# A change to a kernel

A Trainium2 kernel in raw Bass. Each change is traced through the code before it is run; then its result is given, and at the end why.

## The inputs

From the reference program:

~~~python
D_MODEL = 1024
BATCH = 1
SEQ = 1024
DEPTH = 1
CHUNK = 64
N_META = 16
N_SB_HEADS = 8
SB_HEAD_DIM = 64
SB_WIDTH = N_SB_HEADS * SB_HEAD_DIM
CONV_CHANNELS = 512
CONV_KERNEL = 31
MIX_WIDTH = SB_WIDTH + CONV_CHANNELS
IN_COLS = 3 * SB_WIDTH + 2 * CONV_CHANNELS
D_FF = ((8 * D_MODEL // 3 + 255) // 256) * 256
QUERY_BLOCK = 128
EPS = 1e-6
kernel_name = "hybrid_stickbreak_conformer_conv_block"
_drawn_inputs = setup_inputs
def setup_inputs(seed: int = 0) -> dict:
    key = jax.random.key(seed)
    ks = jax.random.split(key, 16)
    f32 = jnp.float32
    nrm = lambda k, shape, s: jax.random.normal(k, shape, f32) * s
    return {
        "x": jax.random.normal(ks[0], (BATCH, SEQ, D_MODEL), f32),
        "meta_tokens": nrm(ks[1], (N_META, D_MODEL), 1.0),
        "mix_norm_g": 1.0 + nrm(ks[2], (DEPTH, D_MODEL), 0.02),
        "w_in": nrm(ks[3], (DEPTH, D_MODEL, IN_COLS), D_MODEL ** -0.5),
        "conv_dw_w": nrm(ks[4], (DEPTH, CONV_KERNEL, CONV_CHANNELS), CONV_KERNEL ** -0.5),
        "conv_dw_b": nrm(ks[5], (DEPTH, CONV_CHANNELS), 0.02),
        "conv_ln_g": 1.0 + nrm(ks[6], (DEPTH, CONV_CHANNELS), 0.02),
        "conv_ln_b": nrm(ks[7], (DEPTH, CONV_CHANNELS), 0.02),
        "w_out": nrm(ks[8], (DEPTH, MIX_WIDTH, D_MODEL), MIX_WIDTH ** -0.5),
        "ffn_norm_g": 1.0 + nrm(ks[9], (DEPTH, D_MODEL), 0.02),
        "w_gate": nrm(ks[10], (DEPTH, D_MODEL, D_FF), D_MODEL ** -0.5),
        "w_up": nrm(ks[11], (DEPTH, D_MODEL, D_FF), D_MODEL ** -0.5),
        "w_down": nrm(ks[12], (DEPTH, D_FF, D_MODEL), D_FF ** -0.5),
        "final_norm_g": 1.0 + nrm(ks[13], (D_MODEL,), 0.02),
    }
def setup_inputs(seed=0):
    import zlib
    import numpy as np
    out = dict(_drawn_inputs(seed))
    spreads = {}
    factors = {'mix_norm_g': 4.137,
     'conv_dw_b': 3.813,
     'conv_ln_g': 15.863,
     'conv_ln_b': 36.056,
     'ffn_norm_g': 4.37,
     'final_norm_g': 20.543}
    for name, (base, spread) in spreads.items():
        noise = np.random.default_rng([zlib.crc32(name.encode()), seed]).standard_normal(out[name].shape)
        drawn = base * np.exp(spread * noise) if base else spread * noise
        out[name] = __import__('jax').numpy.asarray(drawn.astype(out[name].dtype))
    for name, factor in factors.items():
        out[name] = (out[name] * factor).astype(out[name].dtype)
    return out
~~~

## The kernel

This version passes the check below. Parts that the changes do not touch are left out, as marked.

~~~python
import math
from contextlib import ExitStack
import concourse.bass as bass
from concourse import mybir
F32 = mybir.dt.float32
F32R = mybir.dt.float32r
BF16 = mybir.dt.bfloat16
ALU = mybir.AluOpType
ACT = mybir.ActivationFunctionType
P = 128
BANK = 512
PASSES = ((0, 0), (0, 1), (1, 0))
def hybrid_block(nc, x, meta_tokens, mix_norm_g, w_in, conv_dw_w, conv_dw_b, conv_ln_g, conv_ln_b,
                 w_out, ffn_norm_g, w_gate, w_up, w_down, final_norm_g, out, v_dram):
    D = x.shape[2]
    L = x.shape[1]
    META = meta_tokens.shape[0]
    T = META + L
    KD = D // P
    KH = KD // 2
    TILES = L // P
    CONV_K, CH = conv_dw_w.shape[1], conv_dw_w.shape[2]
# ... lines 23 to 25 left out
    DH = 64
    PAIRS = SB // (2 * DH)
    KB = T // P + 1
    PAD = CONV_K - 1 - META
    FRONT = P - META
    SCALE = 1.0 / math.sqrt(DH)
    BUFS = 5
# ... lines 33 to 40 left out
    W3 = 2 * (-(-T // 6))
    ALL_TOKENS = [(g * W3, min(W3, T - g * W3)) for g in range(3)]
    OUT_TOKENS = [(META + g * BANK, BANK) for g in range(L // BANK)]
    UNITS = [(0, 1), (0, 2), (0, 0), (1, 0), (0, 7), (1, 1), (1, 7), (1, 2),
             (0, 6), (0, 3), (1, 6), (1, 3), (0, 5), (0, 4), (1, 5), (1, 4)]
    assert sorted(UNITS) == [(h, i) for h in range(2) for i in range(TILES)]
    def width(i):
        return META + P * (i + 1)
# ... lines 49 to 58 left out
        for _, i in UNITS:
            c.append(c[-1] + len(f(i)))
        return c
    CZ, CT = counted(z_chunks), counted(t_banks)
    NZ, NT, NU, NG = CZ[-1], CT[-1], len(UNITS), 2
# ... lines 64 to 75 left out
    NP = CONV_K + 3
    ctx = ExitStack()
    with ctx:
        def sem(name):
            return ctx.enter_context(nc.semaphore(name))
        def region(name, size, *stages):
            found = []
            for tensors in stages:
                with ExitStack() as stack:
                    for n, shape, dt in tensors:
                        found.append(stack.enter_context(nc.sbuf_tensor(n, shape, dt)))
            ctx.enter_context(nc.sbuf_tensor(name, [P, size], F32))
            return found
        HL = L // 2
        (hn_hi, hn_lo, wo_lo, wo_hi, wo_raw, t_hi, t_lo, ost, gfb) = region(
            "region1", 2 * KD * T,
            [("hn_hi", [P, KD, T], F32R), ("hn_lo", [P, KD, T], F32R)],
            [("wo_lo", [P, KD, D], F32R), ("wo_hi", [P, KD, D], F32R)],
            [("wo_raw", [P, KD, D], F32)],
            [("t_hi", [P, 4, KH, HL], F32R), ("t_lo", [P, 4, KH, HL], F32R)],
            [("ost", [P, 2, D], F32), ("gfb", [P, D], F32)])
        (xin, xnorm, g1b, v_stage, qst, kd, wbeta, gq, w_t, vs, b0_hi, b0_lo, b1_hi, b1_lo, hn2f,
         skip_1, act_lo, wd_hi, wd_lo, act_hi, skip_2, act_f, skip_3, wd_f) = region(
            "region2", 5 * KD * HL,
            [("xin", [P, 2, D], F32), ("xnorm", [P, 2, D], F32), ("g1b", [P, D], F32),
             ("v_stage", [P, 2, SB], F32)],
            [("qst", [P, 2, L], F32R), ("kd", [P, 2, 2, T], F32R), ("wbeta", [P, BUFS, KB * P], F32),
             ("gq", [P, BUFS, T], F32), ("w_t", [P, 4, 4, P], F32), ("vs", [P, KB, P], F32)],
            [("b0_hi", [P, KD, HL], F32R), ("b0_lo", [P, KD, HL], F32R), ("b1_hi", [P, KH, HL], F32R),
             ("b1_lo", [P, KH, HL], F32R), ("hn2f", [P, 2, KD, HL], F32)],
            [("skip_1", [P, 3 * KD * HL], F32), ("act_lo", [P, 2, L], F32R), ("wd_hi", [P, 2, D], F32R),
             ("wd_lo", [P, 2, D], F32R), ("act_hi", [P, 2, L], F32R)],
            [("skip_2", [P, 3 * KD * HL], F32), ("act_f", [P, 2, L], F32), ("skip_3", [P, 2 * D], F32),
             ("wd_f", [P, 2, D], F32)])
        (wv_hi, wv_lo, mix) = region(
            "region3", KD * L,
            [("wv_hi", [P, KD, SB], F32R), ("wv_lo", [P, KD, SB], F32R)],
            [("mix", [P, TILES, KD, P], F32)])
        (wp_hi, wp_lo, ms_hi, ms_lo, xn2, g2b, wb_hi, wb_lo, sil, skip_4, wb_f) = region(
            "region4", 4 * KD * P,
            [("wp_hi", [P, 2, KD, P], F32R), ("wp_lo", [P, 2, KD, P], F32R)],
            [("ms_hi", [P, 2, 4, P], F32R), ("ms_lo", [P, 2, 4, P], F32R), ("xn2", [P, D], F32),
# ... lines 118 to 127 stand in the diff
            return ctx.enter_context(nc.sbuf_tensor(name, shape, dt))
        raw = keep("raw", [P, 2, KD * P], F32)
        ones = keep("ones", [P, 1], F32)
        zeros = keep("zeros", [P, 1], F32)
        ident = keep("ident", [P, P], F32)
# ... lines 133 to 139 stand in the diff
        rstd = keep("rstd", [P, 3 * (TILES + 1)], F32)
        bn6 = keep("bn6", [P, 6], F32)
        bn2 = keep("bn2", [P, 2 * TILES], F32)
        ln_var = keep("ln_var", [P, TILES], F32)
        ln_rstd = keep("ln_rstd", [P, TILES], F32)
        ps = ctx.enter_context(nc.psum_tensor("ps", [P, 8, BANK], F32))
        PJ, Z, TB, PV = 0, 2, 4, 6
# ... lines 147 to 149 left out
        def w_hi_of(n):
            return slot_of(wa_hi, wb_hi, n)
        def w_lo_of(n):
            return slot_of(wa_lo, wb_lo, n)
        def w_f_of(n):
            return slot_of(wa_f, wb_f, n)
# ... lines 156 to 158 left out
        par_loaded, g1_loaded, g2_loaded, gf_loaded = sem("par_loaded"), sem("g1_loaded"), sem("g2_loaded"), sem("gf_loaded")
        x_loaded = [sem("x_loaded0"), sem("x_loaded1")]
        consts, par_t, par_ready = sem("consts"), sem("par_t"), sem("par_ready")
        x_sumsq, x_var, x_rstd, xn_ready = sem("x_sumsq"), sem("x_var"), sem("x_rstd"), sem("xn_ready")
        xt_ready, xhi_ready, xlo_ready = sem("xt_ready"), sem("xhi_ready"), sem("xlo_ready")
        raw_loaded = [sem("raw_loaded0"), sem("raw_loaded1")]
        whi_done, wlo_done = sem("whi_done"), sem("wlo_done")
        v_ready, v_copied = sem("v_ready"), sem("v_copied")
        v_stored = [sem("v_stored0"), sem("v_stored1")]
# ... lines 168 to 174 stand in the diff
        ln_back, ln_silu, ms_hi_s, ms_lo_s, ms_used = sem("ln_back"), sem("ln_silu"), sem("ms_hi_s"), sem("ms_lo_s"), sem("ms_used")
        wo_loaded = [sem(f"wo_loaded{n}") for n in range(4)]
        wo_hi_s, wo_lo_s = sem("wo_hi_s"), sem("wo_lo_s")
        wo_ready, h_ready = sem("wo_ready"), sem("h_ready")
        xres_loaded = [sem("xres_loaded0"), sem("xres_loaded1")]
        h_sumsq, h_var, h_rstd, hn_ready = sem("h_sumsq"), sem("h_var"), sem("h_rstd"), sem("hn_ready")
        ht_ready, hf_ready, hhi_ready, hlo_ready = sem("ht_ready"), sem("hf_ready"), sem("hhi_ready"), sem("hlo_ready")
        t_summed, thi_ready, tlo_ready = sem("t_summed"), sem("thi_ready"), sem("tlo_ready")
        fw_loaded, fu_loaded, s_summed, fhi_done, flo_done = sem("fw_loaded"), sem("fu_loaded"), sem("s_summed"), sem("fhi_done"), sem("flo_done")
        wd_loaded, dhi_done, dlo_done = sem("wd_loaded"), sem("dhi_done"), sem("dlo_done")
        p_ready, c_copied, c_added = sem("p_ready"), sem("c_copied"), sem("c_added")
        silu_done, prod_done = sem("silu_done"), sem("prod_done")
        act_hi_s, act_lo_s, d_ready, d_added = sem("act_hi_s"), sem("act_lo_s"), sem("d_ready"), sem("d_added")
        o_sumsq, o_var, o_rstd, o_ready = sem("o_sumsq"), sem("o_var"), sem("o_rstd"), sem("o_ready")
        o_stored = [sem("o_stored0"), sem("o_stored1")]
        def past(n):
            return n + 1
        WO_AT = 6
        AHEAD = BUFS - 1
        HELD_BACK = 2
# ... lines 195 to 199 left out
        def pj_bank(kind, g):
            return PJ + GROUPS.index((kind, g)) % 2
# ... lines 202 to 210 left out
        def freed(kind, g, p):
            if kind == "cg":
                return pj_free_act, BY_ACT.index((kind, g, p)) + 1
            return pj_free_dve, BY_DVE.index((kind, g, p)) + 1
# ... lines 215 to 270 left out
        def _(sp):
            def load_x(t):
                if t >= 2:
                    sp.wait_ge(xn_ready, t - 1)
                if t == 0:
                    sp.dma_start(xin[0:META, 0, :], meta_tokens).then_inc(x_loaded[0], 16)
                else:
                    sp.dma_start(xin[:, t % 2, :], x[0, (t - 1) * P:t * P, :]).then_inc(x_loaded[t % 2], 16)
            def load_chunk(j, dst, src, slot=None):
                sp.wait_ge(wlo_done, j - 1)
                sp.dma_start(dst, src).then_inc(raw_loaded[slot], 16)
            def tile_of(slot):
                return raw[:, slot, :].rearrange("p (k c) -> p k c", k=KD)
            def load_tile(j, slot, src_t, col):
                load_chunk(j, tile_of(slot), src_t[:, :, bass.ds(col, P)], slot)
            load_x(0)
            load_x(1)
            sp.dma_start(g1b[:, :], mix_norm_g[0].partition_broadcast(P)).then_inc(g1_loaded, 16)
            for j in range(4):
                if j < 2:
                    sp.dma_start(raw[:, j, :].rearrange("p (k c) -> p k c", k=2),
# ... lines 292 to 296 left out
            sp.dma_start(par_nat[0:CONV_K, :], conv_dw_w[0]).then_inc(par_loaded, 16)
            for n, v in enumerate((conv_dw_b, conv_ln_g, conv_ln_b)):
                sp.dma_start(par_nat[CONV_K + n:CONV_K + n + 1, :], v[0:1, :]).then_inc(par_loaded, 16)
            for t in range(6, TILES + 1):
                load_x(t)
            def load_weight(kind, p):
                j = nth_weight(kind, p)
                load_tile(j, j % 2, w_in_t, {"cg": CG0, "ca": CA0, "k": K0, "q": Q0}[kind] + P * p)
            for kind, p in WEIGHTS[:4]:
                load_weight(kind, p)
            sp.wait_ge(v_stored[0], 16 * 5)
            sp.wait_ge(v_stored[1], 16 * 4)
            sp.wait_ge(v_zeroed, 1)
            def copy_keys(p, g, cols):
                sp.wait_ge(*freed("k", g, p))
                sp.dma_start(kd[DH:2 * DH, :, :, cols].bitcast(F32), kd[0:DH, :, :, cols].bitcast(F32)).then_inc(k_dup, 16)
            def pair_loads(p):
                more = p + 1 < PAIRS
                if more:
                    for kind, q in WEIGHTS[4 + 4 * p:6 + 4 * p]:
                        load_weight(kind, q)
                else:
                    copy_keys(p, 1, slice(0, 2 * W3))
                sp.wait_ge(pv_used, past(NT * p))
                sp.dma_start(vs[FRONT:P, 0, :], v_dram[0:META, bass.ds(P * p, P)]).then_inc(v_loaded, 16)
                sp.dma_start(vs[:, 1:KB, :], v_dram[META:T, bass.ds(P * p, P)].rearrange(
                    "(b p) c -> p b c", p=P)).then_inc(v_loaded, 16)
                if more:
                    for kind, q in WEIGHTS[6 + 4 * p:8 + 4 * p]:
                        load_weight(kind, q)
                if more:
                    copy_keys(p, 1, slice(0, 2 * W3))
                copy_keys(p, 2, slice(2 * W3, T))
            for p in range(PAIRS):
                pair_loads(p)
            sp.wait_ge(*used_up("q", PAIRS - 1))
            for n in range(4):
                ks = slice(2 * n, 2 * n + 2)
                sp.dma_start(wo_raw[:, ks, :], w_out_t[:, ks, :]).then_inc(wo_loaded[n], 16)
            sp.dma_start(g2b[:, :], ffn_norm_g[0].partition_broadcast(P)).then_inc(g2_loaded, 16)
            def load_block(b):
                if b == 0:
                    sp.wait_ge(wlo_done, CH_GU)
                else:
                    sp.wait_ge(flo_done, LO_NTH[b - 1, 4] + 1)
                    sp.wait_ge(s_summed, 4 * b)
                src = (w_gate_t, w_up_t)[b % 2]
                f = 2 * (b // 2)
                sp.dma_start(raw_f, src[:, :, P * f:P * (f + 2)]).then_inc(fw_loaded, 16)
            load_block(0)
            sp.wait_ge(conv_step, past((CONV_K + 1) * PAIRS))
            for kh in range(2):
                sp.dma_start(w_f_of(NTH[1, kh + 1]), w_up_t[:, KH * kh:KH * (kh + 1), 0:P]).then_inc(fu_loaded, 16)
            for i in range(TILES):
                sp.wait_ge(ms_lo_s, ms_count(i, 1))
                sp.dma_start(mix[:, i, :, :].rearrange("p k t -> p (k t)"),
                             x[0, i * P:(i + 1) * P, :]).then_inc(xres_loaded[i % 2], 16)
            def load_down(c):
                if c == 0:
                    sp.wait_ge(tlo_ready, 5)
                else:
                    sp.wait_ge(d_ready, 16 * c)
                sp.dma_start(wd_f[:, :, :], w_down_t[:, 2 * c:2 * c + 2, :]).then_inc(wd_loaded, 16)
# ... lines 360 to 367 left out
            sp.wait_ge(p_ready, len(PRODUCTS))
            sp.dma_start(gfb[:, :], final_norm_g.partition_broadcast(P)).then_inc(gf_loaded, 16)
            for n, i in enumerate(DOWN_TILES):
                sp.wait_ge(o_ready, n + 1)
                sp.dma_start(out[0, i * P:(i + 1) * P, :], ost[:, n % 2, :]).then_inc(o_stored[n % 2], 16)
            for s in o_stored:
                sp.wait_ge(s, 16 * TILES // 2)
        @block.gpsimd
        def _(pool):
# ... lines 377 to 383 left out
            pool.affine_select(out=ident[:, :], in_=ident[:, :], compare_op=ALU.not_equal, fill=1.0,
                               base=0, pattern=[[-1, P]], channel_multiplier=1).then_inc(consts, 1)
            pool.affine_select(out=ident_bf[:, :], in_=ident_bf[:, :], compare_op=ALU.not_equal, fill=1.0,
                               base=0, pattern=[[-1, P]], channel_multiplier=1).then_inc(consts, 1)
            pool.affine_select(out=mask_bf[:, :], in_=mask_bf[:, :], compare_op=ALU.is_ge, fill=0.0,
                               base=0, pattern=[[1, P]], channel_multiplier=-1).then_inc(consts, 1)
            def root(src, v, dst, scale, ready, n, v_sem, r_sem):
                pool.wait_ge(ready, n)
                pool.tensor_scalar(v, src, scale, EPS, ALU.mult, ALU.add).then_inc(v_sem, 1)
# ... lines 393 to 407 left out
            for t in range(2, TILES + 1):
                if t < 6:
                    lo(t - 2, t % 2, wv(wv_lo, t - 2), wv(wv_hi, t - 2))
                x_root(t)
            def lo_weight(kind, p):
                j = nth_weight(kind, p)
                lo(j, j % 2, wp(wp_lo, j % 2), wp(wp_hi, j % 2))
# ... lines 415 to 421 stand in the diff
            pool.wait_ge(v_stored[0], 16 * 5)
            pool.wait_ge(v_stored[1], 16 * 4)
            pool.memset(vs[:, 0, :], 0.0).then_inc(v_zeroed, 1)
            pool.memset(wbeta[:, :, 0:FRONT], 0.0).then_inc(front_zeroed, 1)
            for kind, p in WEIGHTS[4:]:
                lo_weight(kind, p)
            def ln_root(i):
                pool.wait_ge(ln_agg, i + 1)
                pool.tensor_scalar(ln_var[:, i:i + 1], bn2[:, 2 * i + 1:2 * i + 2], 1.0, EPS, ALU.mult, ALU.add).then_inc(ln_var_s, 1)
# ... lines 431 to 446 left out
            for k in range(NU - WO_AT - 2, 4):
                w_out_lo(k)
            ln_root(0)
            for k in range(max(4, NU - WO_AT - 2), KD):
                w_out_lo(k)
# ... lines 452 to 462 left out
            def weight_sum(b, k):
# ... lines 464 to 467 left out
                if s_ == "S1":
                    pool.wait_ge(fw_loaded, 16 * (b + 1))
                    pool.tensor_tensor(dst, quarter(1, 0), quarter(1, 1), ALU.add).then_inc(s_summed, 1)
# ... lines 471 to 526 left out
        def _(act):
            def hi(j, slot, dst, wait=None):
# ... lines 529 to 531 left out
                act.activation(dst, raw[:, slot, :], ACT.Copy).then_inc(whi_done, 1)
# ... lines 533 to 544 left out
            def evac_x(t):
                n, c0 = (META, 0) if t == 0 else (P, META + (t - 1) * P)
                act.wait_ge(xt_ready, t + 1)
                b = (TB, Z)[t % 2]
                act.activation(hn_hi[:, :, c0:c0 + n],
                               ps[:, b:b + 2, :].rearrange("p b (k n) -> p (b k) n", k=4)[:, :, 0:n],
                               ACT.Copy).then_inc(xhi_ready, 1)
            def copy_v(b):
# ... lines 553 to 555 left out
                act.activation(v_stage[:, b % 2, :], ps[:, PV + b % 2, :], ACT.Copy).then_inc(v_copied, 1)
                act.wait_ge(v_copied, b + 1)
                if b < T // P:
                    act.dma_start(v_dram[b * P:(b + 1) * P, :], v_stage[:, b % 2, :]).then_inc(v_stored[b % 2], 16)
                else:
                    n = T - b * P
                    act.dma_start(v_dram[b * P:T, :], v_stage[P - n:P, b % 2, :]).then_inc(v_stored[b % 2], 16)
# ... lines 563 to 566 left out
            for t in range(TILES + 1):
# ... lines 568 to 570 left out
                evac_x(t)
                if t + 2 <= TILES:
                    square_x(t + 2)
                if t == 7:
                    hi_weight("cg", 0)
                if t == 8:
                    hi_weight("ca", 0)
# ... lines 578 to 599 stand in the diff
            act.wait_ge(v_stored[0], 16 * 5)
            act.wait_ge(v_stored[1], 16 * 4)
            act.wait_ge(xlo_ready, TILES + 1)
            def split_hi(kind, g, p):
                c0, n = tok(kind, g)
                act.wait_ge(pj_ready, pj_count(kind, g, p))
                if g == 0:
                    act.wait_ge(z_ready, past(NZ * p))
                for h in range(2):
                    dst = kd[0:DH, h, 0, c0:c0 + n] if kind == "k" else qst[0:DH, h, g * BANK:(g + 1) * BANK]
                    act.activation(dst, ps[DH * h:DH * h + DH, pj_bank(kind, g), 0:n], ACT.Copy).then_inc(pj_hi, 1)
            def mix_hi(i, part):
                if i and part == 0:
                    act.wait_ge(ms_used, i)
                if i and part == 1:
                    act.wait_ge(wo_ready, 2 * i)
                if part:
                    act.wait_ge(ln_silu, 4 * (i + 1))
                act.activation(ms_hi[:, part, :, :], mix[:, i, 4 * part:4 * part + 4, :], ACT.Copy).then_inc(ms_hi_s, 1)
            def pair(p, more):
                if more:
# ... lines 621 to 627 stand in the diff
                    hi_weight(*WEIGHTS[6 + 4 * p], used_up("k", p))
                split_hi("q", 0, p)
                def sigmoids(n):
                    h, i = UNITS[n]
                    act.wait_ge(t_ready, past(NT * p + (CT[n - AHEAD] if n >= BUFS else 0)))
                    chunks = z_chunks(i)
                    for c, (c0, _, used) in enumerate(chunks):
                        m = CZ[n] + c
                        act.wait_ge(z_ready, past(NZ * p + m + 1))
                        zp = ps[:, Z_BANKS[m], 0:used]
                        act.activation(gq[:, n % BUFS, c0:c0 + used], zp, ACT.Sigmoid, scale=-SCALE)
                        act.activation(wbeta[:, n % BUFS, FRONT + c0:FRONT + c0 + used], zp, ACT.Sigmoid, scale=SCALE).then_inc(z_free, 1)
                def copy_t(n):
                    for b, blocks in enumerate(t_banks(UNITS[n][1])):
                        m = CT[n] + b
                        act.wait_ge(t_ready, past(NT * p + m + 1))
                        act.wait_ge(pv_used, past(NT * p + max(m - 3, 0)))
                        c = len(blocks) * P
                        act.activation(w_t[:, m % 4, 0:len(blocks), :].rearrange("p b t -> p (b t)"),
                                       ps[:, TB + m % 2, 0:c], ACT.Copy).then_inc(t_copied, 1)
                def evac_attention(g, n):
                    act.wait_ge(pv_used, past(NT * p + CT[n + 1]))
                    act.activation(mix[:, 4 * g:4 * g + 4, bass.ds(p, 1), :].rearrange("p i a t -> p i (a t)"),
                                   ps[:, PV + g, :].rearrange("p (i t) -> p i t", i=4),
                                   ACT.Copy).then_inc(pv_evac, 1)
                for n in range(HELD_BACK):
                    sigmoids(n)
                split_hi("q", 1, p)
                for n in range(HELD_BACK, AHEAD):
                    sigmoids(n)
                for n in range(NU):
                    if n + AHEAD < NU:
                        sigmoids(n + AHEAD)
                    copy_t(n)
                    if n == 2 and more:
                        hi_weight(*WEIGHTS[7 + 4 * p], used_up("q", p))
                    if n == FIRST_HALF + 2:
                        evac_attention(0, FIRST_HALF)
                        if not more:
                            act.wait_ge(pv_evac, past(NG * PAIRS - 1))
                            mix_hi(0, 0)
                    if not more and WO_AT <= n < WO_AT + KD:
                        k = n - WO_AT
                        act.wait_ge(wo_loaded[k // 2], 16)
                        act.activation(wo_hi[:, k, :], wo_raw[:, k, :], ACT.Copy).then_inc(wo_hi_s, 1)
# ... lines 673 to 682 left out
            def ln_silu_of(i):
                act.wait_ge(ln_back, i + 1)
                for c in range(4):
                    act.activation(mix[:, i, 4 + c, :], ps[:, Z + 1, c * P:(c + 1) * P], ACT.Silu,
                                   bias=par[:, c, CONV_K + 2:CONV_K + 3],
                                   scale=par[:, c, CONV_K + 1:CONV_K + 2]).then_inc(ln_silu, 1)
# ... lines 689 to 694 left out
            def evac_h(i):
                c = slice((i % 4) * P, (i % 4 + 1) * P)
                act.wait_ge(ht_ready, i + 1)
                act.activation(hn2f[:, i // 4, :, c],
                               ps[:, TB:TB + 2, :].rearrange("p b (k t) -> p (b k) t", k=4), ACT.Copy).then_inc(hf_ready, 1)
            def hi_h(i):
                c = slice((i % 4) * P, (i % 4 + 1) * P)
                act.wait_ge(hf_ready, i + 1)
                if i < 4:
                    act.activation(b0_hi[:, :, c], hn2f[:, 0, :, c], ACT.Copy).then_inc(hhi_ready, 1)
                else:
                    act.activation(b1_hi[:, :, c], hn2f[:, 1, KH:KD, c], ACT.Copy).then_inc(hhi_ready, 1)
            def weight_hi(b, k):
# ... lines 708 to 716 left out
                act.activation(w_hi_of(n), src, ACT.Copy).then_inc(fhi_done, 1)
            def up_first_hi(k):
                act.wait_ge(fu_loaded, 32)
                act.activation(w_hi_of(NTH[1, k]), w_f_of(NTH[1, k]), ACT.Copy).then_inc(fhi_done, 1)
            def t_high(t, i0, i1):
                act.wait_ge(t_summed, t_done(t, i1 - 1))
                act.activation(t_hi[:, T_AT[t], :, t_cols(i0, i1)], t_f(t, i0, i1), ACT.Copy).then_inc(thi_ready, 1)
            act.wait_ge(pv_evac, past(NG * PAIRS))
            ln_silu_of(0)
            mix_hi(0, 1)
            for i in range(TILES):
# ... lines 728 to 731 left out
                if i == 2:
                    act.wait_ge(conv_step, past((CONV_K + 1) * PAIRS))
# ... lines 734 to 749 left out
            def copy(b, k):
                x_, y_, _, _ = banks(b)
# ... lines 752 to 759 left out
                act.activation(cell(act_f if b % 2 else sil, q), ps[:, x_ if k == 1 else y_, :], ACT.Copy).then_inc(c_copied, 1)
# ... lines 761 to 770 left out
            def act_split(c, q):
                act.wait_ge(prod_done, nth_quarter(c, q))
                act.activation(cell(act_hi, q), cell(act_f, q), ACT.Copy).then_inc(act_hi_s, 1)
            def down_hi(c):
# ... lines 775 to 777 left out
                for f in range(2):
                    act.activation(wd_hi[:, f, :], wd_f[:, f, :], ACT.Copy).then_inc(dhi_done, 1)
# ... lines 780 to 824 left out
        def _(dve):
            dve.sem_inc(conv_step, 1)
            dve.wait_ge(consts, 6)
            def norm_x(t):
# ... lines 829 to 832 left out
                dve.scalar_tensor_tensor(out=xnorm[0:r, t % 2, :], in0=xin[0:r, t % 2, :], scalar=rstd[0:r, t:t + 1],
                                         in1=g1b[0:r, :], op0=ALU.mult, op1=ALU.mult).then_inc(xn_ready, 1)
            def lo_x(t):
                n, c0 = (META, 0) if t == 0 else (P, META + (t - 1) * P)
                b = (TB, Z)[t % 2]
                dve.wait_ge(xhi_ready, t + 1)
                dve.tensor_tensor(hn_lo[:, :, c0:c0 + n],
                                  ps[:, b:b + 2, :].rearrange("p b (k n) -> p (b k) n", k=4)[:, :, 0:n],
                                  hn_hi[:, :, c0:c0 + n].bitcast(F32), ALU.subtract).then_inc(xlo_ready, 1)
            norm_x(0)
            norm_x(1)
            for t in range(TILES + 1):
                lo_x(t)
                if t + 2 <= TILES:
                    norm_x(t + 2)
            def glu(g, p):
# ... lines 849 to 856 stand in the diff
                for h in range(2):
                    dve.wait_ge(pj_hi, 2 * order + h + 1)
                    src = ps[DH * h:DH * h + DH, pj_bank(kind, g), 0:n]
                    if kind == "k":
                        dst, high = kd[0:DH, h, 1, c0:c0 + n], kd[0:DH, h, 0, c0:c0 + n]
                    else:
                        dst, high = qst[DH:2 * DH, h, g * BANK:(g + 1) * BANK], qst[0:DH, h, g * BANK:(g + 1) * BANK]
                    last = dve.tensor_tensor(dst, src, high.bitcast(F32), ALU.subtract)
# ... lines 865 to 880 stand in the diff
                        dve.wait_ge(v_ready, TILES + 1)
                    dve.tensor_tensor(mix[:, :, bass.ds(4 + p, 1), :].rearrange("p i a t -> p i (a t)"),
                                      acc[:, 0, :].rearrange("p (i t) -> p i t", i=TILES),
                                      acc[:, 1, :].rearrange("p (i t) -> p i t", i=TILES), ALU.add).then_inc(conv_step, 1)
            def some_taps(p, taps, n):
                for _ in range(n):
# ... lines 887 to 889 left out
            dve.tensor_copy(par[:, :, :], ps[:, PJ, 0:4 * NP].rearrange("p (c n) -> p c n", c=4)).then_inc(par_ready, 1)
            for g in range(3):
                glu(g, 0)
            taps = [list(range(CONV_K + 1)) for _ in range(PAIRS)]
            some_taps(0, taps[0], 24)
            def w_out_lo(k):
                dve.wait_ge(wo_hi_s, k + 1)
                dve.tensor_tensor(wo_lo[:, k, :], wo_raw[:, k, :], wo_hi[:, k, :].bitcast(F32),
                                  ALU.subtract).then_inc(wo_lo_s, 1)
# ... lines 899 to 902 left out
            def pair(p, more):
                now, ahead = taps[p], taps[p + 1] if more else None
                if more:
# ... lines 906 to 917 left out
                for n, (h, i) in enumerate(UNITS):
                    w = width(i)
                    dve.wait_ge(z_free, past(NZ * p + CZ[n + 1]))
                    dve.tensor_tensor_scan(out=gq[:, n % BUFS, 0:w][:, ::-1],
                                           data0=gq[:, n % BUFS, 0:w][:, ::-1], data1=ones_row(w),
                                           initial=1.0, op0=ALU.mult, op1=ALU.mult).then_inc(scanned, 1)
                    dve.wait_ge(scanned, NU * p + n + 1)
                    dve.tensor_tensor(wbeta[:, n % BUFS, FRONT:FRONT + w - 1], wbeta[:, n % BUFS, FRONT:FRONT + w - 1],
                                      gq[:, n % BUFS, 1:w], ALU.mult).then_inc(w_ready, 1)
                    if n == HELD_BACK - 1:
                        split_lo("q", 1, p)
                    if more and (n < 2 or n > 8):
# ... lines 930 to 937 stand in the diff
                if p + 2 == PAIRS:
                    for g in range(2):
                        split_lo("k", g, p + 1)
            def ones_row(w):
                return ones[:, 0:1].broadcast_to([P, w])
            for p in range(PAIRS):
                pair(p, p + 1 < PAIRS)
            def ln_stats(i):
                dve.wait_ge(ln_t, i + 1)
                dve.bn_stats(bn6[:, :], ps[:, Z, :]).then_inc(ln_stat, 1)
                dve.wait_ge(ln_stat, i + 1)
                dve.bn_aggr(bn2[:, 2 * i:2 * i + 2], bn6[:, :]).then_inc(ln_agg, 1)
            def ln_normalise(i):
                dve.wait_ge(ln_rstd_s, i + 1)
                dve.wait_ge(ln_agg, i + 1)
                dve.tensor_scalar(mix[:, i, 4:8, :].rearrange("p k t -> p (k t)"), ps[:, Z, :],
                                  bn2[:, 2 * i:2 * i + 1], ln_rstd[:, i:i + 1], ALU.subtract, ALU.mult).then_inc(ln_norm, 1)
            def residual(i):
                dve.wait_ge(xres_loaded[i % 2], 16 * (i // 2 + 1))
                hrow = mix[:, i, :, :].rearrange("p k t -> p (k t)")
                for dh in range(2):
                    dve.wait_ge(wo_ready, 2 * i + dh + 1)
                    c = slice(dh * BANK, (dh + 1) * BANK)
                    dve.tensor_tensor(hrow[:, c], ps[:, (PJ, PV)[i % 2] + dh, :], hrow[:, c], ALU.add).then_inc(h_ready, 1)
            def norm_h(i):
# ... lines 963 to 966 left out
                dve.scalar_tensor_tensor(out=xn2[:, :], in0=mix[:, i, :, :].rearrange("p k t -> p (k t)"),
                                         scalar=rstd[:, n:n + 1], in1=g2b[:, :], op0=ALU.mult, op1=ALU.mult).then_inc(hn_ready, 1)
            def lo_h(i):
# ... lines 970 to 974 left out
                else:
                    dve.tensor_tensor(b1_lo[:, :, c], hn2f[:, 1, KH:KD, c], b1_hi[:, :, c].bitcast(F32),
                                      ALU.subtract).then_inc(hlo_ready, 1)
            def t_sum(t, i):
                c = slice((i - 4) * P, (i - 3) * P)
                b11, b21, b12, b22 = hn2f[:, 0, 0:KH, c], hn2f[:, 0, KH:KD, c], hn2f[:, 1, 0:KH, c], hn2f[:, 1, KH:KD, c]
# ... lines 981 to 992 left out
                    dve.tensor_tensor(b21, b21, b22, ALU.subtract).then_inc(t_summed, 1)
            def t_low(n, t, i0, i1):
                dve.wait_ge(thi_ready, n)
                dve.wait_ge(t_summed, t_done(t, i1 - 1))
                c = t_cols(i0, i1)
                dve.tensor_tensor(t_lo[:, T_AT[t], :, c], t_f(t, i0, i1), t_hi[:, T_AT[t], :, c].bitcast(F32),
                                  ALU.subtract).then_inc(tlo_ready, 1)
# ... lines 1000 to 1005 stand in the diff
                mix_lo(i, 1)
                if i >= 2:
                    lo_h(i - 2)
                if i + 1 < TILES:
                    ln_stats(i + 1)
                    ln_normalise(i + 1)
                if i >= 1:
# ... lines 1013 to 1018 left out
            def addition(b, q):
                x_, y_, z_, w_ = (ps[:, n, :] for n in banks(b))
                of = act_f if b % 2 else sil
                dve.wait_ge(p_ready, NTH[b, AFTER[q]] + 1)
                if q == "U4":
# ... lines 1024 to 1026 left out
                    dve.tensor_tensor(cell(of, "C12"), x_, cell(of, "C22"), ALU.add).then_inc(c_added, 1)
                elif q == "C11":
                    dve.wait_ge(c_copied, copied(b, 1))
                    dve.tensor_tensor(cell(of, q), z_, cell(of, q), ALU.add).then_inc(c_added, 1)
                elif q == "C22":
                    dve.wait_ge(c_added, added(b, "U4"))
                    dve.tensor_tensor(cell(of, q), x_, cell(of, q), ALU.add).then_inc(c_added, 1)
                else:
                    dve.wait_ge(c_added, added(b, "U4"))
                    dve.tensor_tensor(cell(of, q), w_, cell(of, q), ALU.add).then_inc(c_added, 1)
# ... lines 1037 to 1057 left out
            def product(c, q):
# ... lines 1059 to 1065 left out
                dve.tensor_tensor(cell(act_f, q), cell(sil, q), u, ALU.mult).then_inc(prod_done, 1)
# ... lines 1067 to 1070 left out
            def down(c, after=None):
                for n in range(2 * TILES):
# ... lines 1073 to 1078 left out
                    dve.tensor_tensor(hrow, ps[:, TB + n % 4, :], hrow, ALU.add).then_inc(d_added, 1)
# ... lines 1080 to 1110 left out
            def norm_out(i):
# ... lines 1112 to 1115 left out
                dve.scalar_tensor_tensor(out=ost[:, i % 2, :],
                                         in0=mix[:, DOWN_TILES[i], :, :].rearrange("p k t -> p (k t)"),
                                         scalar=rstd[:, n:n + 1], in1=gfb[:, :], op0=ALU.mult, op1=ALU.mult).then_inc(o_ready, 1)
# ... lines 1119 to 1121 left out
        def _(pe):
# ... lines 1123 to 1135 left out
            def project_v(b):
                c0 = min(b * P, T - P)
# ... lines 1138 to 1153 left out
            for c in range(4):
                last = pe.transpose(ps[:, PJ, c * NP:(c + 1) * NP], par_nat[:, c * P:(c + 1) * P], ident[0:NP, 0:NP])
            last.then_inc(par_t, 1)
            def groups(which):
                for kind, g, p in which:
                    n_ = PROJ.index((kind, g, p))
                    bank = pj_bank(kind, g)
# ... lines 1161 to 1165 left out
                    earlier = [t for t in PROJ[:n_] if pj_bank(*t[:2]) == bank]
                    if earlier:
                        pe.wait_ge(*freed(*earlier[-1]))
                    for q in range(1, PAIRS):
                        if (kind, g, p) in groups_of(q)[:2]:
                            pe.wait_ge(z_free, past(NZ * (q - 1) + max(m + 1 for m in range(NZ) if Z_BANKS[m] == bank)))
                    slot = nth_weight(kind, p) % 2
                    c0, n = tok(kind, g)
                    w_, hn = (wp_hi, wp_lo), (hn_hi, hn_lo)
                    for k in range(KD):
                        for s, m in PASSES:
                            last = pe.matmul(ps[:, bank, 0:n], w_[s][:, slot, k, :], hn[m][:, k, c0:c0 + n],
                                             start=(k == 0 and s == m == 0), stop=(k == KD - 1 and s == 1))
                    last.then_inc(pj_ready, 1)
            groups(PROJ[:6])
            for b in range(TILES - 2, TILES + 1):
                project_v(b)
            def pair(p, behind):
                todo = groups_of(p)
                groups(todo[2:-1])
# ... lines 1186 to 1191 stand in the diff
                    d0 = META + i * P
                    for c, (c0, cols, used) in enumerate(z_chunks(i)):
                        m = CZ[n] + c
                        if z_before(m):
                            pe.wait_ge(z_free, past(NZ * p + z_before(m)))
                        if m in (2, 3):
                            pe.wait_ge(*freed(*(todo[-2] if m == 2 else todo[-1])))
                        for part in range(2):
                            last = pe.matmul(ps[:, Z_BANKS[m], 0:cols], qst[:, h, i * P:(i + 1) * P],
                                             kd[:, h, part, c0:c0 + cols], start=(part == 0),
                                             stop=(part == 1 and c0 + used <= d0))
                        lo, hi = max(d0, c0), c0 + used
                        if hi > lo:
                            last = pe.matmul(ps[:, Z_BANKS[m], lo - c0:hi - c0], ident_bf[:, :],
                                             mask_bf[:, lo - d0:hi - d0], start=False, stop=True)
                        last.then_inc(z_ready, 1)
                def transpose_w(n, banks):
                    h, i = UNITS[n]
                    for b in banks:
                        m = CT[n] + b
                        if b == 0:
                            pe.wait_ge(w_ready, NU * p + n + 1)
                            pe.wait_ge(front_zeroed, 1)
                        pe.wait_ge(t_copied, past(NT * p + max(m - 1, 0)))
                        for j, kb in enumerate(t_banks(i)[b]):
                            last = pe.transpose(ps[:, TB + m % 2, j * P:(j + 1) * P],
                                                wbeta[:, n % BUFS, kb * P:(kb + 1) * P], ident[:, :])
                        last.then_inc(t_ready, 1)
                def attend(n):
                    h, i = UNITS[n]
                    if n == 0:
                        pe.wait_ge(pv_evac, past(NG * p))
                        pe.wait_ge(v_loaded, 32 * (p + 1))
                    for b, blocks in enumerate(t_banks(i)):
                        m = CT[n] + b
                        pe.wait_ge(t_copied, past(NT * p + m + 1))
                        for j, kb in enumerate(blocks):
                            last = pe.matmul(ps[DH * h:DH * h + DH, PV + i // 4, (i % 4) * P:(i % 4 + 1) * P],
                                             vs[:, kb, DH * h:DH * h + DH], w_t[:, m % 4, j, :],
                                             start=(kb == 0), stop=(kb == i + 1))
                        last.then_inc(pv_used, 1)
# ... lines 1233 to 1246 stand in the diff
                        attend(n - 1)
                    if n < NU:
                        transpose_w(n, range(2, nb))
            groups(groups_of(0)[:2])
            for p in range(PAIRS - 1):
                pair(p, {NU - 1: lambda: groups(groups_of(p + 1)[:1]), NU: lambda: groups(groups_of(p + 1)[1:2])})
            def ln_forward(i):
                if i == 0:
                    pe.wait_ge(conv_step, past((CONV_K + 1) * PAIRS))
                else:
                    pe.wait_ge(ln_norm, i)
                for c in range(4):
                    last = pe.transpose(ps[:, Z, c * P:(c + 1) * P], mix[:, i, 4 + c, :], ident[:, :])
                last.then_inc(ln_t, 1)
            def ln_backward(i):
                pe.wait_ge(ln_norm, i + 1)
                pe.wait_ge(ln_silu, 4 * i)
                for c in range(4):
                    last = pe.transpose(ps[:, Z + 1, c * P:(c + 1) * P], mix[:, i, 4 + c, :], ident[:, :])
                last.then_inc(ln_back, 1)
            def w_out_part(i, part):
# ... lines 1268 to 1271 left out
                for dh in range(2):
                    if i >= 2 and part == 0:
                        pe.wait_ge(h_ready, 2 * (i - 2) + dh + 1)
                    for k in range(4):
                        for s, m in PASSES:
                            last = pe.matmul(ps[:, (PJ, PV)[i % 2] + dh, :], ms[s][:, part, k, :],
# ... lines 1278 to 1291 left out
            def first_tile():
                pe.wait_ge(z_free, past(NZ * PAIRS))
# ... lines 1294 to 1348 left out
            pe.wait_ge(pv_evac, past(NG * PAIRS))
# ... lines 1350 to 1392 left out
def kernel(**inputs):
# ... lines 1394 to 1405 left out
    width = inputs["w_out"].shape[1] - inputs["conv_dw_w"].shape[2]
# ... lines 1407 to 1410 left out
~~~

## The check

Each version is built for the chip and then run in the instruction-level simulator with its race detector on. The run must end, and the outputs must be finite and agree with the reference within bounds. A version can fail by a data race, a semaphore race, a deadlock, NaN or inf, wrong values, a read of memory that it has not written, or a refusal by the build. The simulator fills memory that was never written with NaN and refuses most reads of bytes that still belong to an earlier tile.

## Change 1, to the kernel above

~~~diff
--- before.py
+++ after.py
@@ -118,10 +118,10 @@
              ("g2b", [P, D], F32)],
             [("wb_hi", [P, 2, KH, P], F32R), ("wb_lo", [P, 2, KH, P], F32R), ("sil", [P, 2, L], F32)],
             [("skip_4", [P, 2, KH, P], F32), ("wb_f", [P, 2, KH, P], F32)])
-        (par_nat, u_pad, u_next, acc, wa_hi, wa_lo, skip_5, wa_f) = region(
-            "region5", PAD + 2 * T + 2 * L,
+        (par_nat, u_pad, acc, wa_hi, wa_lo, skip_5, wa_f) = region(
+            "region5", 2 * (PAD + T) + 2 * L,
             [("par_nat", [NP, CH], F32)],
-            [("u_pad", [P, PAD + T], F32), ("u_next", [P, T], F32), ("acc", [P, 2, L], F32)],
+            [("u_pad", [P, 2, PAD + T], F32), ("acc", [P, 2, L], F32)],
             [("wa_hi", [P, 4, KH, P], F32R), ("wa_lo", [P, 4, KH, P], F32R)],
             [("skip_5", [P, 4, KH, P], F32), ("wa_f", [P, 4, KH, P], F32)])
         def keep(name, shape, dt):
@@ -133,7 +133,6 @@
         ident_bf = keep("ident_bf", [P, P], BF16)
         mask_bf = keep("mask_bf", [P, P], BF16)
         par = keep("par", [P, 4, NP], F32)
-        parp = keep("parp", [P, NP], F32)
         half = keep("half", [P, 1], F32)
         sumsq = keep("sumsq", [P, 3 * (TILES + 1)], F32)
         var = keep("var", [P, 3 * (TILES + 1)], F32)
@@ -168,7 +167,7 @@
         pj_ready, pj_free_dve, pj_free_act = sem("pj_ready"), sem("pj_free_dve"), sem("pj_free_act")
         pj_hi = sem("pj_hi")
         k_dup, v_loaded, v_zeroed = sem("k_dup"), sem("v_loaded"), sem("v_zeroed")
-        u_zeroed, u_ready, conv_step = sem("u_zeroed"), sem("u_ready"), sem("conv_step")
+        u_zeroed, conv_step = sem("u_zeroed"), sem("conv_step")
         z_ready, z_free, scanned, w_ready = sem("z_ready"), sem("z_free"), sem("scanned"), sem("w_ready")
         front_zeroed, t_ready, t_copied, pv_used, pv_evac = sem("front_zeroed"), sem("t_ready"), sem("t_copied"), sem("pv_used"), sem("pv_evac")
         ln_t, ln_stat, ln_agg, ln_var_s, ln_rstd_s, ln_norm = sem("ln_t"), sem("ln_stat"), sem("ln_agg"), sem("ln_var_s"), sem("ln_rstd_s"), sem("ln_norm")
@@ -415,7 +414,7 @@
             for kind, p in WEIGHTS[:2]:
                 lo_weight(kind, p)
             pool.wait_ge(par_ready, 1)
-            pool.memset(u_pad[:, 0:PAD], 0.0).then_inc(u_zeroed, 1)
+            pool.memset(u_pad[:, :, 0:PAD], 0.0).then_inc(u_zeroed, 1)
             for kind, p in WEIGHTS[2:4]:
                 lo_weight(kind, p)
             pool.wait_ge(xlo_ready, TILES + 1)
@@ -578,22 +577,15 @@
                 if t >= 3:
                     copy_v(t - 3)
             def sigmoid_gate(p, which):
-                if p:
-                    act.wait_ge(u_ready, 2 * p)
+                if p >= 2:
+                    act.wait_ge(conv_step, past((CONV_K + 1) * (p - 1)))
                 for g in which:
                     c0, n = ALL_TOKENS[g]
                     act.wait_ge(pj_ready, pj_count("cg", g, p))
-                    act.activation(u_next[:, c0:c0 + n], ps[:, pj_bank("cg", g), 0:n], ACT.Sigmoid).then_inc(pj_free_act, 1)
-            def conv_input(p):
-                act.wait_ge(conv_step, past((CONV_K + 1) * p))
-                act.wait_ge(*freed("ca", 2, p))
-                act.activation(parp[:, :], par[:, bass.ds(p, 1), :].rearrange("p a c -> p (a c)"), ACT.Copy).then_inc(u_ready, 1)
-                act.activation(u_pad[:, PAD:PAD + T], u_next[:, :], ACT.Copy).then_inc(u_ready, 1)
+                    act.activation(u_pad[:, p % 2, PAD + c0:PAD + c0 + n], ps[:, pj_bank("cg", g), 0:n], ACT.Sigmoid).then_inc(pj_free_act, 1)
             act.wait_ge(par_ready, 1)
             sigmoid_gate(0, range(3))
-            act.wait_ge(u_zeroed, 1)
             hi_weight(*WEIGHTS[2], used_up("cg", 0))
-            conv_input(0)
             hi_weight(*WEIGHTS[3], used_up("ca", 0))
             for b in range(TILES - 2, TILES + 1):
                 copy_v(b)
@@ -621,7 +613,6 @@
                     sigmoid_gate(p + 1, range(2 if p else 0, 3))
                     hi_weight("k", p, used_up("cg", p + 1))
                     hi_weight("q", p, used_up("ca", p + 1))
-                    conv_input(p + 1)
                 for g in range(0 if more else 2, 3):
                     split_hi("k", g, p)
                 if more:
@@ -849,8 +840,8 @@
                 c0, n = ALL_TOKENS[g]
                 dve.wait_ge(pj_ready, pj_count("ca", g, p))
                 dve.wait_ge(*freed("cg", 2, p))
-                dve.tensor_tensor(u_next[:, c0:c0 + n], ps[:, pj_bank("ca", g), 0:n], u_next[:, c0:c0 + n],
-                                  ALU.mult).then_inc(pj_free_dve, 1)
+                u = u_pad[:, p % 2, PAD + c0:PAD + c0 + n]
+                dve.tensor_tensor(u, ps[:, pj_bank("ca", g), 0:n], u, ALU.mult).then_inc(pj_free_dve, 1)
             def split_lo(kind, g, p):
                 c0, n = tok(kind, g)
                 order = SPLIT.index((kind, g, p))
@@ -865,16 +856,21 @@
                 last.then_inc(pj_free_dve, 1)
             def tap(p, j):
                 base = (CONV_K + 1) * p
+                if j < CONV_K:
+                    u, w = u_pad[:, p % 2, j:j + L], par[:, p, j:j + 1]
                 if j == 0:
-                    dve.wait_ge(u_ready, 2 * p + 2)
-                    dve.tensor_scalar(acc[:, 0, :], u_pad[:, 0:L], parp[:, 0:1], parp[:, CONV_K:CONV_K + 1],
+                    if p == 0:
+                        dve.wait_ge(u_zeroed, 1)
+                    dve.wait_ge(*freed("ca", 2, p))
+                    dve.wait_ge(conv_step, past(base))
+                    dve.tensor_scalar(acc[:, 0, :], u, w, par[:, p, CONV_K:CONV_K + 1],
                                       ALU.mult, ALU.add).then_inc(conv_step, 1)
                 elif j == 1:
-                    dve.tensor_scalar(acc[:, 1, :], u_pad[:, 1:1 + L], parp[:, 1:2], None, ALU.mult).then_inc(conv_step, 1)
+                    dve.tensor_scalar(acc[:, 1, :], u, w, None, ALU.mult).then_inc(conv_step, 1)
                 elif j < CONV_K:
                     dve.wait_ge(conv_step, past(base + j - 1))
-                    dve.scalar_tensor_tensor(out=acc[:, j % 2, :], in0=u_pad[:, j:j + L], scalar=parp[:, j:j + 1],
-                                             in1=acc[:, j % 2, :], op0=ALU.mult, op1=ALU.add).then_inc(conv_step, 1)
+                    dve.scalar_tensor_tensor(out=acc[:, j % 2, :], in0=u, scalar=w, in1=acc[:, j % 2, :],
+                                             op0=ALU.mult, op1=ALU.add).then_inc(conv_step, 1)
                 else:
                     dve.wait_ge(conv_step, past(base + CONV_K))
                     if p == 0:
@@ -930,8 +926,8 @@
                         some_taps(p + 1, ahead, 1)
                     elif not more:
                         some_taps(p, now, 1)
-                    if not more and n >= WO_AT + 2:
-                        w_out_lo(n - WO_AT - 2)
+                    if not more and n >= WO_AT + 6:
+                        w_out_lo(n - WO_AT - 6)
                     if not more and n == NU - 2:
                         mix_lo(0, 0)
                 assert more or not now
@@ -1000,6 +996,8 @@
             ln_stats(0)
             ln_normalise(0)
             mix_lo(1, 0)
+            for k in range(4, KD):
+                w_out_lo(k)
             for i in range(TILES):
                 if i >= 1:
                     residual(i - 1)
@@ -1186,6 +1184,8 @@
                 def scores(n):
                     h, i = UNITS[n]
                     if n == 0:
+                        pe.wait_ge(k_dup, 32 * p + 16)
+                    if width(i) > 2 * W3 and all(width(j) <= 2 * W3 for _, j in UNITS[:n]):
                         pe.wait_ge(k_dup, 32 * (p + 1))
                     if n == 0 or i >= 4 and all(j < 4 for _, j in UNITS[:n]):
                         pe.wait_ge(*freed("q", i // 4, p))
@@ -1233,14 +1233,17 @@
                 for n in range(HELD_BACK):
                     scores(n)
                 groups(todo[-1:])
-                for n in range(HELD_BACK, AHEAD):
+                for n in range(HELD_BACK, AHEAD - 1):
                     scores(n)
                 for n in range(NU + 1):
-                    if n + AHEAD < NU:
+                    if 0 < n and n + AHEAD < NU:
                         scores(n + AHEAD)
                     if n < NU:
                         nb = len(t_banks(UNITS[n][1]))
                         transpose_w(n, range(min(2, nb)))
+                    if n == 0:
+                        scores(AHEAD - 1)
+                        scores(AHEAD)
                     if n in behind:
                         behind[n]()
                     if n:
~~~

### Trace

1. Hunks in order.
 - region5: `u_pad` becomes `[P, 2, PAD + T]` and `u_next` goes.
 - `parp` goes.
 - `u_ready` goes.
 - Pool memset covers the pads of both slots.
 - ACT: `sigmoid_gate` writes `u_pad[:, p % 2, ...]` and waits on `conv_step` for p >= 2. `conv_input` and ACT's `u_zeroed` wait go, as does the call in `pair`.
 - DVE `glu` multiplies in `u_pad`.
 - DVE `tap` reads `u_pad` and `par` directly, with waits on `u_zeroed`, `freed("ca", 2, p)` and `conv_step`.
 - DVE `w_out_lo` starts at n = WO_AT + 6, and k from 4 to KD run after `mix_lo(1, 0)`.
 - PE `scores`: wait `k_dup >= 32p+16` at n = 0, and `32(p+1)` at the first wide unit.
 - PE `pair`: `scores(3)` and `scores(4)` move behind `transpose_w(0)`.

2. Sizes. META = 16, T = 1040, PAD = 31-1-16 = 14, L = 1024. The region is 2*1054 + 2048 = 4156 floats. The wa stages need 4*4*128 = 2048 floats twice, 4096, which fits. Growth is 14 floats, and `parp` gives back 34. `par_nat` spans floats 0..511, so only slot 0 (0..1053) overlaps it.

3. Does anything write `u_pad` while `par_nat` is live? ACT keeps `act.wait_ge(par_ready, 1)` before `sigmoid_gate(0, ...)`, and Pool waits for `par_ready` before its memset. `par_ready` is raised by the DVE copy of the transposed PSUM data, after `par_nat` was read. The overlap is safe.

4. Waits lost with `conv_input(p)`: `conv_step >= past(32p)`, `freed("ca", 2, p)`, the two `u_ready` increments and, for p = 0, `u_zeroed`. The first two and `u_zeroed` reappear in `tap(p, 0)`. For p = 0 the values are conv_step 1 (from `dve.sem_inc`), for p = 1 33, for p = 3 97. They cover the previous pair's final add that reads `acc`.

5. Can a gate overwrite a slot still being read? Gates 0 and 1 write fresh slots. Gate 2 writes slot 0, last read by the taps of pair 0, and waits `past(32*1)` = 33, which is all 32 steps of pair 0. Gate 3 waits 65, all of pair 1. The old gate p waited `u_ready >= 2p`, whose last increment followed `conv_step >= past(32(p-1))`, the same amount of progress. So neither a new overlap nor a new cycle arises there.

6. DVE reads `par`, which DVE itself wrote. The Vector pipeline does not make a same-engine read-after-write safe, so a semaphore chain is needed. `par_ready` goes to ACT, ACT's gate raises `pj_free_act`, `glu` waits `freed("cg", 2, p)`, and `tap` waits `freed("ca", 2, p)`, raised by `glu`. That chain covers both `par` and the three slices of `u_pad`. Operands `par[:, p, j:j+1]` are `[P, 1]` fp32 in SBUF, which is legal.

7. The pads. Both slots' first 14 columns are zeroed in one memset. DVE waits `u_zeroed` at p = 0, ahead of every later tap in its queue. Gates write from column PAD on, so the pads stay zero.

8. `w_out_lo`. NU = 16 and WO_AT = 6: n = 12..15 gives k = 0..3, then `range(4, KD)` gives 4..7. Pool's `range(NU - WO_AT - 2, 4)` is range(8, 4), empty, and its second range is range(8, 8). So each k is done once, and `wo_lo_s` reaches 8. Could DVE block before k = 4? `mix_lo(1, 0)` needs `mix_hi(1, 0)`, which waits `ms_used` 1, raised on PE by the w_out work. Whether PE asks for 4 or 8 of `wo_lo_s` at part 0 is in lines left out, so this stays open.

9. PE reorder. Widths are 16 + 128(i+1). Units 0..4 are (0,1), (0,2), (0,0), (1,0), (0,7). At n = 0 `transpose_w(0)` needs `w_ready` for unit 0, which needs z of unit 0 and ACT's `sigmoids(0)`; both precede. ACT issues `sigmoids(0)`, `sigmoids(1)`, the q split, then `sigmoids(2)` and `sigmoids(3)`. ACT may stall in `sigmoids(3)` until PE passes the transpose, but the transpose needs nothing after that on ACT. Unit 0 has blocks kb 0..2, and its m = 0 wait is `past(NT*p)`, already met by the previous pair. `scores(3)` and `scores(4)` follow, then n = 1 calls `scores(5)`. Each unit is scored once and no cycle appears.

10. Which columns need the second key copy? W3 = 2*174 = 348, so 2*W3 = 696. width(4) = 656 fits, width(7) = 1040 does not. Unit 4, (0, 7), is the first wide one, so the `32 * (p + 1)` wait stands there. Units 0..3 reach at most column 400. By columns the split is right.

11. Does `k_dup >= 32p+16` mean that the first copy has landed? SP issues `copy_keys(p, 1, slice(0, 2 * W3))` and then `copy_keys(p, 2, slice(2 * W3, T))`, both with `.then_inc(k_dup, 16)`. Between them stands only `sp.wait_ge(*freed("k", 2, p))` (for the last pair also the v loads); no wait on `k_dup`. For p = 0, DVE's split of k group 2 can finish while copy 1 is in flight. PE runs `groups(todo[2:-1])` before the scores, so the third key group does not depend on `scores(0)`, and copy 2 can be issued before PE's wait is met.

12. Values at p = 0. The destination starts at 64 partitions, so each copy spreads over 16 engines, and each engine adds 1 when its part lands. Wait value 16 can be met by 16 from copy 1, or by 10 from copy 1 and 6 from copy 2. The Trainium skill's page "DMA: Bandwidth & Descriptors" says that with two DMAs in flight on one semaphore, a wait for the first's count can pass before the first has fully landed, and that one issuing queue gives no FIFO completion. The old wait, 32(p+1), was the total of both and so unambiguous.

13. Could another line order them? For p = 1 the wait is 48, and copies 3 and 4 stand in the same relation. `v_loaded` is waited at full totals, in `attend`, later than `scores(0)`. Other partial waits shown use split semaphores (`x_loaded[t % 2]`, `wo_loaded[n]`). Nothing printed puts copy 2 after PE's wait.

14. Weighing. The convolution rewrite closes by `conv_step` and the `freed` chains. The hidden `wo_lo_s` wait is a lesser risk. The `k_dup` wait comes in pair 0 and can be met by increments of either copy; its memory consequence would be PE reading `kd[64:128, ...]` unordered with copy 1, but the ambiguous wait is the root. The forecast is a semaphore race on `k_dup`, with a data race on `kd` as the nearest alternative name.

Verdict before the run: it fails with a semaphore race (chance of passing: 9 in 100).

### Result

The version failed with a semaphore race.

~~~text
SemaphoreRace: SP (I-104) increments semaphore 128:k_dup from 16 to 32 and is not ordered after PE (I-5765)'s wait for it >= 16, which can be met by SP (I-102) (incremented it to 16) and also by this update: on hardware the wait may pass after either.
~~~

## Trying a fix

Steps 11 and 12 found it: I-102 and I-104 are pair 0's two `copy_keys` transfers on `k_dup`, and I-5765 is PE's wait for 16 in `scores(0)`. The second copy must be issued after the first has landed; a wait on SP orders them and leaves every count unchanged.

~~~diff
--- before.py
+++ after.py
@@ -309,4 +309,6 @@
             def copy_keys(p, g, cols):
                 sp.wait_ge(*freed("k", g, p))
+                if g == 2:
+                    sp.wait_ge(k_dup, 32 * p + 16)
                 sp.dma_start(kd[DH:2 * DH, :, :, cols].bitcast(F32), kd[0:DH, :, :, cols].bitcast(F32)).then_inc(k_dup, 16)
             def pair_loads(p):
~~~

Copy 2 now follows all 16 increments of copy 1, so PE's wait for `32 * p + 16` means one thing. Copy 1 of the next pair follows PE's full wait through `z_ready` and the key split. SP waits only for a DMA it has already issued, so no cycle arises, and no total moves. The remaining risk is a fault hidden so far, likeliest the left-out `wo_lo_s` wait of step 8; it is judged smaller than the chance of a pass. Chance of passing: 80 in 100.

The patched version passed the check.

The pass confirms that the wait added in `copy_keys` closes the race, and that the moved `w_out_lo` calls, which the forecast doubted with a guess at left-out lines, do no harm in the simulator; the patched version was not run on a chip. The patch cures the fault. The try's "must be issued after the first has landed" is too strict: issuing copy 2 after PE's wait, or giving it its own semaphore, would also do. The patch gives up the overlap of each pair's two key copies and holds SP's queue meanwhile. No other printed wait needs the same mend.

## Why change 1 failed

For a wait for at least a count, an uncounted increment is safe if it is ordered after the wait or after the counted increments; copy 2 was neither. The skill's DMA page agrees: a later DMA's engine completions can fill an earlier one's count. The previous kernel waited for `32 * (p + 1)`, the total. On a chip the early wait could let PE read upper-half `kd` keys before copy 1 has landed: harm by that page, not run.

The trace in hindsight. The forecast was right. Steps 11 and 12 decided it.

Step 11 is false in "Between them stands only": for the last pair `sp.wait_ge(pv_used, past(NT * p))` stands there too. It follows the previous pair's attends, so it does not order copy 2 after PE's wait.

Step 13 is false in "Other partial waits shown use split semaphores": `pool.wait_ge(fw_loaded, 16 * (b + 1))` uses one semaphore, with later loads held by `s_summed` and `flo_done`.

Step 10 leans on left-out `z_chunks`; step 8 leaves the `wo_lo_s` wait open. The patched version keeps the moved `w_out_lo`, the reordered scores and the convolution rewrite, so those doubts are settled in the simulator only.

To carry over. When a wait counts only some of the DMAs that increment one semaphore, check that each later DMA is issued only after that wait or after the earlier DMA has landed, or counts on its own semaphore.
